# A change to a kernel

A Trainium2 kernel in Tile. Each change is traced through the code before it is run; then its result is given, and at the end why.

## The inputs

From the reference program:

~~~python
D_MODEL = 1024
BATCH = 1
SEQ = 1024
DEPTH = 2
HEAD_DIM = 64
SWA_HEADS = 6
SWA_KV_HEADS = 2
SWA_GROUP = SWA_HEADS // SWA_KV_HEADS
WINDOW = 128
POOL_WINDOWS = (2, 4, 8, 16)
POOL_GROUP_DIM = 64
POOL_DIM = POOL_GROUP_DIM * len(POOL_WINDOWS)
MLA_HEADS = 6
Q_LORA = 256
KV_LORA = 128
QK_NOPE = 64
QK_ROPE = 32
V_HEAD = 64
QK_HEAD = QK_NOPE + QK_ROPE
ROPE_THETA = 10000.0
Q_BLOCK = 128
N_BUCKETS = 32
MAX_DISTANCE = 128
SWA_Q_DIM = SWA_HEADS * HEAD_DIM
SWA_KV_DIM = SWA_KV_HEADS * HEAD_DIM
MLA_OUT_DIM = MLA_HEADS * V_HEAD
IN_SPLITS = (SWA_Q_DIM, SWA_KV_DIM, SWA_KV_DIM, POOL_DIM, Q_LORA, KV_LORA, QK_ROPE)
IN_DIM = sum(IN_SPLITS)
MIX_DIM = SWA_Q_DIM + POOL_DIM + MLA_OUT_DIM
D_FF = -(-8 * D_MODEL // (3 * 256)) * 256
EPS = 1e-6
kernel_name = "hybrid_swa_pool_mla_block"
_drawn_inputs = setup_inputs
def setup_inputs(seed: int = 0) -> dict:
    key = jax.random.key(seed)
    ks = iter(jax.random.split(key, 32))
    f32 = jnp.float32
    def dense(shape, fan_in):
        return jax.random.normal(next(ks), shape, f32) * fan_in ** -0.5
    def gain(shape):
        return 1.0 + 0.02 * jax.random.normal(next(ks), shape, f32)
    x = jax.random.normal(next(ks), (BATCH, SEQ, D_MODEL), f32)
    offsets = jax.random.randint(next(ks), (BATCH, 1), 0, 4096, dtype=jnp.int32)
    positions = offsets + jnp.arange(SEQ, dtype=jnp.int32)[None, :]
    return {
        "x": x,
        "positions": positions,
        "rel_bias": 0.5 * jax.random.normal(next(ks), (N_BUCKETS, SWA_HEADS), f32),
        "attn_norm": gain((DEPTH, D_MODEL)),
        "w_in": dense((DEPTH, D_MODEL, IN_DIM), D_MODEL),
        "swa_q_gain": gain((DEPTH, HEAD_DIM)),
        "swa_k_gain": gain((DEPTH, HEAD_DIM)),
        "swa_sinks": 0.5 * jax.random.normal(next(ks), (DEPTH, SWA_HEADS), f32),
        "pool_w": dense((DEPTH, len(POOL_WINDOWS), POOL_GROUP_DIM, POOL_GROUP_DIM), POOL_GROUP_DIM),
        "pool_scale": gain((DEPTH, POOL_DIM)),
        "mla_q_a_gain": gain((DEPTH, Q_LORA)),
        "mla_w_qb": dense((DEPTH, Q_LORA, MLA_HEADS * QK_HEAD), Q_LORA),
        "mla_kv_a_gain": gain((DEPTH, KV_LORA)),
        "mla_w_kvb": dense((DEPTH, KV_LORA, MLA_HEADS * (QK_NOPE + V_HEAD)), KV_LORA),
        "mla_q_nope_gain": gain((DEPTH, QK_NOPE)),
        "mla_q_rope_gain": gain((DEPTH, QK_ROPE)),
        "mla_k_nope_gain": gain((DEPTH, QK_NOPE)),
        "mla_k_rope_gain": gain((DEPTH, QK_ROPE)),
        "w_out": dense((DEPTH, MIX_DIM, D_MODEL), MIX_DIM),
        "ffn_norm": gain((DEPTH, D_MODEL)),
        "w_gate": dense((DEPTH, D_MODEL, D_FF), D_MODEL),
        "w_up": dense((DEPTH, D_MODEL, D_FF), D_MODEL),
        "w_down": dense((DEPTH, D_FF, D_MODEL), D_FF),
    }
def setup_inputs(seed=0):
    import zlib
    import numpy as np
    out = dict(_drawn_inputs(seed))
    spreads = {}
    factors = {'attn_norm': 4.373,
     'swa_q_gain': 8.0,
     'swa_k_gain': 8.0,
     'swa_sinks': 64.0,
     'pool_scale': 4.764,
     'mla_q_a_gain': 8.0,
     'mla_kv_a_gain': 8.0,
     'mla_q_nope_gain': 8.0,
     'mla_q_rope_gain': 8.0,
     'mla_k_nope_gain': 8.0,
     'mla_k_rope_gain': 8.0,
     'ffn_norm': 3.028}
    for name, (base, spread) in spreads.items():
        noise = np.random.default_rng([zlib.crc32(name.encode()), seed]).standard_normal(out[name].shape)
        drawn = base * np.exp(spread * noise) if base else spread * noise
        out[name] = __import__('jax').numpy.asarray(drawn.astype(out[name].dtype))
    for name, factor in factors.items():
        out[name] = (out[name] * factor).astype(out[name].dtype)
    return out
~~~

## The kernel

This version passes the check below. Parts that the changes do not touch are left out, as marked.

~~~python
import decimal
from contextlib import ExitStack, nullcontext
from itertools import chain
import numpy as np
import concourse.bass as bass
import concourse.tile as tile
from concourse import mybir
from concourse._compat import with_exitstack
F32 = mybir.dt.float32
F32R = mybir.dt.float32r
I32 = mybir.dt.int32
BF16 = mybir.dt.bfloat16
AF = mybir.ActivationFunctionType
ALU = mybir.AluOpType
AX = mybir.AxisListType
PSUM = bass.MemoryType.PSUM
DRAM = bass.MemoryType.DRAM
P = 128
S = 1024
D = 1024
NT = S // P
KT = D // P
IN = 1312
FF = 2816
NF = FF // P
DEPTH = 2
EPS = 1e-6
NEG = -1.0e30
TWO_PI = 6.283185307179586
@with_exitstack
def trunk(ctx: ExitStack, tc: tile.TileContext, A, out):
    nc = tc.nc
    ve, sc, gp, te, sy = nc.vector, nc.scalar, nc.gpsimd, nc.tensor, nc.sync
    def pool(stack, name, bufs=1, space=None, side=None):
        kw = {}
        if space is not None:
            kw["space"] = space
        if side is not None:
            kw["side"] = side
        if space != DRAM:
            kw["reuse_waits"] = "tile"
        return stack.enter_context(tc.tile_pool(name=name, bufs=bufs, **kw))
    def f(ap):
        return ap.bitcast(F32)
    def split(hi, lo, src):
        sc.copy(hi, src)
        ve.tensor_tensor(out=lo, in0=src, in1=f(hi), op=ALU.subtract)
    def mm3(dst, terms, first=True, last=True):
        n = len(terms)
        for i, (a, b) in enumerate(terms):
            te.matmul(dst, a, b, start=first and i == 0, stop=last and i == n - 1)
    def bcast(row, n):
        return row.unsqueeze(0).to_broadcast([P, n])
    cst = pool(ctx, "cst")
    dram = pool(ctx, "dram", space=DRAM)
    ident = cst.tile([P, P], F32, name="ident")
    nhalf = cst.tile([P, 32], F32, name="nhalf")
    gp.memset(nhalf, -0.5)
    cmask = cst.tile([P, P], F32R, name="cmask")
    identr = cst.tile([P, P], F32R, name="identr")
    invc = cst.tile([P, 2, 16], F32, name="invc")
    sinks = cst.tile([P, DEPTH, 6], F32, name="sinks")
    pscale = cst.tile([P, DEPTH, 2], F32, name="pscale")
    gq = cst.tile([P, DEPTH], F32, name="gq")
    gk = cst.tile([P, DEPTH], F32, name="gk")
    gm = cst.tile([P, DEPTH], F32, name="gm")
    gmk = cst.tile([P, DEPTH], F32, name="gmk")
    bias = cst.tile([P, 6, 256], F32, name="bias")
    cosT = cst.tile([P, NT, 16], F32, name="cosT")
    sinT = cst.tile([P, NT, 16], F32, name="sinT")
    krr = cst.tile([P, NT, 32], F32, name="krr")
    rc = cst.tile([P, NT, 2], F32, name="rc")
    rn = cst.tile([P, NT], F32, name="rn")
    xm = cst.tile([P, NT, KT, P], F32, name="xm")
# ... lines 75 to 78 left out
    xres = dram.tile([S, D], F32, name="xres")
    for l in range(DEPTH):
        xsrc = A["x"][0] if l == 0 else xres
        G = dict(
            ident=ident, xm=xm, xrow=xrow, krr=krr, rc=rc, cosT=cosT, sinT=sinT, bias=bias, sinks=sinks,
            pscale=pscale, invc=invc, nhalf=nhalf, gq=gq, gm=gm, cmask=cmask, identr=identr, rn=rn, xsrc=xsrc, dram=dram)
        phase1(nc, tc, A, l, pool, split, f, bcast, G, (gq, gk, gmk, dram) if l == 0 else None)
        phase2(nc, tc, A, l, pool, split, f, bcast, G)
        phase34(nc, tc, A, l, pool, split, f, bcast, G, xres, out)
def rstd_of(nc, ms, n, nhalf):
    nc.gpsimd.tensor_scalar(out=ms, in0=ms, scalar1=EPS, scalar2=None, op0=ALU.add)
    nc.gpsimd.tensor_tensor(out=ms, in0=ms, in1=nhalf[:, 0:n], op=ALU.pow)
    return ms
def rope(nc, pl, side, dst, src, tabs, t, heads, eng):
    C, Sn = tabs
    sh = [P, heads, 16]
    full = [P, heads, 32]
    a = pl.tile([P, 6, 32], F32, name="ropea", tag="ropea" + side)[:, 0:heads]
    b = pl.tile([P, 6, 32], F32, name="ropeb", tag="ropeb" + side)[:, 0:heads]
    eng.tensor_tensor(out=a, in0=src, in1=C[:, t].unsqueeze(1).to_broadcast(full), op=ALU.mult)
    eng.tensor_tensor(out=b[:, :, 0:16], in0=src[:, :, 16:32],
                      in1=Sn[:, t, 0:16].unsqueeze(1).to_broadcast(sh), op=ALU.mult)
    eng.tensor_tensor(out=b[:, :, 16:32], in0=src[:, :, 0:16],
                      in1=Sn[:, t, 16:32].unsqueeze(1).to_broadcast(sh), op=ALU.mult)
    eng.tensor_tensor(out=dst, in0=a, in1=b, op=ALU.add)
def tables(nc, tc, load, A, bcast, early, one, ps, kr5, G, more):
# ... lines 105 to 107 left out
    rel = one.tile([P, 6], F32, name="rel")
    gp.memset(rel, NEG)
    sy.dma_start(rel[0:32], A["rel_bias"])
    hot = one.tile([P, 512], F32, name="hot", tag="qk")[:, 0:384]
    sy.dma_start(hot[0:33], A["hot"])
    flip = one.tile([P, 4, 128], F32, name="flip", tag="dup")
    sy.dma_start(flip[:, 0], A["flip"])
    acc = ps.tile([P, 512], F32, name="po")
# ... lines 116 to 118 left out
    rows = dram.tile([6, 384], F32, name="rows")
    sy.dma_start(rows.rearrange("h (a b) -> h a b", a=3), vec)
    base = rows[0:6, 0:256]
    T = kr5.bitcast(F32).rearrange("p a b c -> p (a b c)")
# ... lines 123 to 125 left out
    for i in range(3):
        acc = ps.tile([P, 512], F32, name="po")
        c = slice(512 * i, 512 * i + 512)
        te.matmul(acc, flip[:, 0], T[:, c], start=True, stop=True)
        sc.copy(b2[:, c], acc)
    with tc.issue_after(load.ins):
# ... lines 132 to 141 left out
        mask = one.tile([P, P], F32, name="mask", tag="ub")
# ... lines 143 to 150 left out
    slots = [early.tile([P, 4, NT, 16], F32, name="rr", tag="raw", bufs=5) for _ in range(5)]
# ... lines 152 to 158 left out
    def tmp():
        return free.pop(0)
    def rnd(src, scale):
        a = tmp()
        ve.tensor_scalar(out=a, in0=src, scalar1=scale, scalar2=None, op0=ALU.mult)
        ve.tensor_scalar(out=a, in0=a, scalar1=MAGIC, scalar2=None, op0=ALU.add)
        ve.tensor_scalar(out=a, in0=a, scalar1=MAGIC, scalar2=None, op0=ALU.subtract)
        return a
    def fma(x, k, y, o=None):
        o = tmp() if o is None else o
        ve.scalar_tensor_tensor(out=o, in0=x, scalar=float(k), in1=y, op0=ALU.mult, op1=ALU.add)
        return o
    def cut(v, bits):
        m = 2.0 ** bits
        return float(np.floor(v * m) / m)
    MAGIC = float(3 << 22)
# ... lines 175 to 189 left out
    for p in (p1, p2, p3):
        fma(n0, -p, a0, a0)
    turns = None
    for cnt, sz in ((n2, 2 ** 20), (n1, 2 ** 10)):
        fr = (decimal.Decimal(sz) / pi2) % 1
        ch = cut(float(fr), 11)
        cl = float(np.float32(float(fr - decimal.Decimal(ch))))
        big = tmp()
        ve.tensor_scalar(out=big, in0=cnt, scalar1=ch, scalar2=None, op0=ALU.mult)
        whole = rnd(big, 1.0)
        ve.tensor_tensor(out=big, in0=big, in1=whole, op=ALU.subtract)
        fma(cnt, cl, big, big)
        if turns is None:
            turns = big
        else:
            ve.tensor_tensor(out=turns, in0=turns, in1=big, op=ALU.add)
    tw = rnd(turns, 1.0)
    ve.tensor_tensor(out=turns, in0=turns, in1=tw, op=ALU.subtract)
    r = fma(turns, TWO_PI, a0)
    LIM = 3.1415925
    free = [n2, n1, n0, a1] + free
    def wrap(v):
        up, dn = tmp(), tmp()
        ve.tensor_scalar(out=up, in0=v, scalar1=float(np.pi), scalar2=None, op0=ALU.is_gt)
        ve.tensor_scalar(out=dn, in0=v, scalar1=-float(np.pi), scalar2=None, op0=ALU.is_lt)
        fma(up, -TWO_PI, v, v)
        fma(dn, TWO_PI, v, v)
        ve.tensor_scalar(out=up, in0=v, scalar1=LIM, scalar2=-LIM, op0=ALU.min, op1=ALU.max)
        return up
    rs = tmp()
    s = wrap(r)
    sc.activation(sinT, s, AF.Sin)
    ve.tensor_scalar(out=rs, in0=r, scalar1=float(np.pi / 2), scalar2=None, op0=ALU.add)
    c = wrap(rs)
    sc.activation(cosT, c, AF.Sin)
def phase1(nc, tc, A, l, pool, split, f, bcast, G, setup):
    ve, sc, gp, te, sy = nc.vector, nc.scalar, nc.gpsimd, nc.tensor, nc.sync
    cosT, sinT = G["cosT"], G["sinT"]
    ident, xm, xrow, krr = G["ident"], G["xm"], G["xrow"], G["krr"]
    with ExitStack() as ph:
        early = pool(ph, f"p1e_{l}")
# ... lines 231 to 236 left out
        ps_mm = pool(ph, f"p1mm_{l}", bufs=2, space=PSUM)
        ps_sc = pool(ph, f"p1sc_{l}", bufs=2, space=PSUM)
        ps_th = pool(ph, f"p1th_{l}", bufs=1, space=PSUM)
        ps_ta = pool(ph, f"p1ta_{l}", bufs=1, space=PSUM)
        ps_tp = pool(ph, f"p1tp_{l}", bufs=1, space=PSUM)
        ps_o = pool(ph, f"p1o_{l}", bufs=1, space=PSUM)
        gn = early.tile([P, KT], F32, name="gn")
        with tc.high_priority() if l == 0 else nullcontext():
            sy.dma_start(gn, A["attn_norm"][l].rearrange("(k p) -> p k", p=P))
        gkr = ev.tile([P, 32], F32, name="gkr")
        sy.dma_start(gkr, bcast(A["mla_k_rope_gain"][l], 32))
        wB = [[wp.tile([P, IN - 512], F32R, name=f"wb{i}{k}") for k in range(KT)] for i in range(2)]
        wA = [[wp.tile([P, 512], F32R, name=f"wa{i}{k}") for k in range(KT)] for i in range(2)]
        def wcol(i, k, c0, n):
            return wA[i][k][:, c0 : c0 + n] if c0 < 512 else wB[i][k][:, c0 - 512 : c0 - 512 + n]
        hTs, rows = {}, {}
        behind = []
        def head(t):
            junk = early.tile([P, D], BF16, name="junk")
            ms = early.tile([P, 1], F32, name="ms1", bufs=3)
            sc.activation(junk, xrow[t], AF.Square, scale=1.0 / 32.0, accum_out=ms)
            rows[t] = rstd_of(nc, ms, 1, G["nhalf"])
            hT = hTs[t] = hp.tile([P, 2, KT, P], F32R, name="hT")
            for h in range(2):
                tp = ps_th.tile([P, 4, P], F32, name="th")
                for j in range(4):
                    te.transpose(tp[:, j], xm[:, t, 4 * h + j], ident)
                split(hT[:, 0, 4 * h : 4 * h + 4], hT[:, 1, 4 * h : 4 * h + 4], tp)
        with tc.high_priority() if l == 0 else nullcontext():
            if l == 0:
                head(0)
            for i, (c0, n) in enumerate(((0, 512), (512, 400), (912, 400))):
                for k in range(KT):
                    raw = early.tile([P, 512], F32, name="raw", bufs=5)[:, 0:n]
                    load = sy.dma_start(raw, A["w_in"][l, k * P : (k + 1) * P, c0 : c0 + n])
                    hi, lo = wcol(0, k, c0, n), wcol(1, k, c0, n)
                    g = gn[:, k : k + 1]
                    sc.activation(hi, raw, AF.Copy, scale=g)
                    ve.scalar_tensor_tensor(out=lo, in0=raw, scalar=g, in1=f(hi), op0=ALU.mult, op1=ALU.subtract)
                if l == 0 and i == 1:
                    sy.dma_start(xrow[1], A["x"][0, P : 2 * P, :])
        kr5 = one.tile([P, 2, 2, 3 * P], F32R, name="kr5")
# ... lines 279 to 283 left out
        pwr = two.tile([P, 264 * 3], F32, name="pwr", tag="Pt")[:, 0:256].rearrange("p (a b) -> p a b", a=2)
# ... lines 285 to 288 left out
        pwh = one.tile([P, 2, P], F32R, name="pwh")
        pwl = one.tile([P, 2, P], F32R, name="pwl")
        split(pwh, pwl, pwr)
        vprev = None
        uprev = None
        for t in range(NT):
            if t not in hTs:
                with tc.issue_after(behind[t - 2].ins) if l == 0 and t > 1 else nullcontext():
                    head(t)
            hT, r = hTs[t], rows[t]
            def proj(c0, n):
                acc = ps_mm.tile([P, 512], F32, name="acc")
                for k in range(KT):
                    hi, lo = wcol(0, k, c0, n), wcol(1, k, c0, n)
                    te.matmul(acc[:, 0:n], hT[:, 0, k], hi, start=k == 0, stop=False)
                    te.matmul(acc[:, 0:n], hT[:, 0, k], lo, start=False, stop=False)
                    te.matmul(acc[:, 0:n], hT[:, 1, k], hi, start=False, stop=k == KT - 1)
                return acc
            slot = 1 + t % 2
            acc = proj(0, 512)
            qk = ev.tile([P, 512], F32, name="qk")
            behind.append(sc.activation(qk, acc, AF.Copy, scale=r))
            sq = ev.tile([P, 8, 64], F32, name="sq")
            sc.activation(sq.rearrange("p a b -> p (a b)"), qk, AF.Square, scale=0.125)
            ms8 = three.tile([P, 8], F32, name="ms8")
            ve.tensor_reduce(ms8, sq, AX.X, ALU.add)
            r8 = rstd_of(nc, ms8, 8, G["nhalf"])
            qs = two.tile([P, 6, P], F32R, name="qs")
            gqc = G["gq"][:, l : l + 1]
            for b in range(2):
                dup = ev.tile([P, 4, 2, 64], F32, name="dup")
# ... lines 320 to 323 left out
                tp = ps_ta.tile([P, 4, P], F32, name="ta")
                for j in range(4):
                    te.transpose(tp[:, j], dup[:, j].rearrange("p a c -> p (a c)"), ident)
                nq = 4 if b == 0 else 2
                dst = qs[:, 4 * b : 4 * b + nq]
                sc.activation(dst, tp[:, 0:nq], AF.Copy, scale=gqc)
                ve.scalar_tensor_tensor(
                    out=dst[64:128], in0=tp[64:128, 0:nq], scalar=gqc[64:128], in1=f(dst[64:128]),
                    op0=ALU.mult, op1=ALU.subtract)
            kc = slice(slot * P, slot * P + P)
            split(kr5[:, 0, :, kc], kr5[:, 1, :, kc], tp[:, 2:4])
            if slot == 2:
                gp.tensor_copy(kr5[:, :, :, 0:P], f(kr5[:, :, :, 2 * P : 3 * P]))
            acc = proj(512, 512)
            vt = three.tile([P, 2, 2, 64], F32R, name="vt")
# ... lines 339 to 342 left out
            ub = ev.tile([P, 256], F32, name="ub")
            sc.activation(ub, acc[:, 128:384], AF.Copy, scale=r)
            ms4 = three.tile([P, 4], F32, name="ms4")
            cn = ev.tile([P, 416], F32, name="cn")
# ... lines 347 to 349 left out
            jk = ev.tile([P, 256], F32, name="jk")
            for i, (c0, n) in enumerate(((0, 256), (256, 128), (384, 32))):
                sc.activation(jk[:, 0:n], cn[:, c0 : c0 + n], AF.Square, scale=float(n) ** -0.5,
                              accum_out=ms4[:, i : i + 1])
            r3 = rstd_of(nc, ms4[:, 0:3], 3, G["nhalf"])
            gp.tensor_copy(G["rc"][:, t], r3[:, 0:2])
            krn = ev.tile([P, 32], F32, name="krn")
            ve.scalar_tensor_tensor(out=krn, in0=cn[:, 384:416], scalar=r3[:, 2:3], in1=gkr, op0=ALU.mult, op1=ALU.mult)
            kt = ev.tile([P, 4, 16], F32, name="kt")
            for i, (a, tb) in enumerate(((0, cosT), (16, sinT), (0, sinT), (16, cosT))):
                gp.tensor_tensor(out=kt[:, i], in0=krn[:, a : a + 16], in1=tb[:, t], op=ALU.mult)
            gp.tensor_tensor(out=krr[:, t, 0:16], in0=kt[:, 0], in1=kt[:, 1], op=ALU.subtract)
            gp.tensor_tensor(out=krr[:, t, 16:32], in0=kt[:, 2], in1=kt[:, 3], op=ALU.add)
            tp = ps_ta.tile([P, 4, P], F32, name="ta")
            for j in range(3):
                te.transpose(tp[:, j], cn[:, j * P : (j + 1) * P], ident)
            sc.copy(xm[:, t, 5:8], tp[:, 0:3])
            if t % 2 == 0:
                uT = two.tile([P, 2, 16 + 2 * P], F32, name="uT")
                if t == 0:
                    gp.memset(uT[:, :, 0:16], 0.0)
                else:
                    gp.tensor_copy(uT[:, :, 0:16], uprev[:, :, 2 * P : 2 * P + 16])
            tp = ps_ta.tile([P, 4, P], F32, name="ta")
            for j in range(2):
                te.transpose(tp[:, j], ub[:, j * P : (j + 1) * P], ident)
            c0 = 16 + (t % 2) * P
            sc.copy(uT[:, :, c0 : c0 + P], tp[:, 0:2])
            if t % 2 == 1:
                W = 16 + 2 * P
                for k in range(2):
                    u = uT[:, k]
                    sa = one.tile([P, W], F32, name="sa")
                    sb = one.tile([P, W], F32, name="sb")
                    gp.tensor_tensor(out=sa[:, 1:W], in0=u[:, 1:W], in1=u[:, 0 : W - 1], op=ALU.add)
                    if k == 1:
                        gp.tensor_tensor(out=sb[:, 3:W], in0=sa[:, 3:W], in1=sa[:, 1 : W - 2], op=ALU.add)
                        gp.tensor_tensor(out=sa[:, 7:W], in0=sb[:, 7:W], in1=sb[:, 3 : W - 4], op=ALU.add)
                    st = 3 if k == 0 else 15
                    hs = (st + 1) // 2
                    gp.tensor_tensor(out=sb[64:128, st:W], in0=sa[64:128, st:W],
                                     in1=sa[64:128, st - hs : W - hs], op=ALU.add)
                    dd = one.tile([P, 2 * P], F32, name="dd")
                    for g, src in ((2 * k, sa), (2 * k + 1, sb)):
                        p0 = 64 * (g % 2)
                        pr = slice(p0, p0 + 64)
                        wv = 1.0 / (2 << g)
                        ve.scalar_tensor_tensor(
                            out=dd[pr], in0=src[pr, 16:W], scalar=wv, in1=u[pr, 16:W],
                            op0=ALU.mult, op1=ALU.subtract)
                        if t == 1:
                            hd = one.tile([P, 16], F32, name="hd")
                            gp.tensor_tensor(out=hd[pr], in0=src[pr, 16:32], in1=G["invc"][pr, k], op=ALU.mult)
                            gp.tensor_tensor(out=dd[pr, 0:16], in0=hd[pr], in1=u[pr, 16:32], op=ALU.subtract)
                    dh = one.tile([P, 2 * P], F32R, name="dh")
                    dl = one.tile([P, 2 * P], F32R, name="dl")
                    split(dh, dl, dd)
                    po = ps_o.tile([P, 512], F32, name="po")
                    te.matmul(po[:, 0 : 2 * P], pwh[:, k], dh, start=True, stop=False)
                    te.matmul(po[:, 0 : 2 * P], pwh[:, k], dl, start=False, stop=False)
                    te.matmul(po[:, 0 : 2 * P], pwl[:, k], dh, start=False, stop=True)
                    sc.activation(xm[:, t - 1 : t + 1, 3 + k], po[:, 0 : 2 * P].rearrange("p (a b) -> p a b", a=2),
                                  AF.Copy, scale=G["pscale"][:, l, k : k + 1])
                uprev = uT
            k0 = (slot - 1) * P if t else slot * P
            nk = 256 if t else 128
            mx = three.tile([P, 6], F32, name="mx")
            sm = three.tile([P, 6], F32, name="sm")
            for g in range(2):
                gs = slice(3 * g, 3 * g + 3)
                Pt = two.tile([P, 3, 264], F32, name="Pt")
                gp.tensor_copy(Pt[:, :, nk : nk + 1], G["sinks"][:, l, gs].unsqueeze(2))
                for i0, ni in ((0, 2), (2, 1)):
                    s = ps_sc.tile([P, 2, 256], F32, name="s")
# ... lines 424 to 427 left out
                    h0 = 3 * g + i0
                    ve.tensor_tensor(out=Pt[:, i0 : i0 + ni, 0:nk], in0=s[:, 0:ni, 0:nk],
                                     in1=G["bias"][:, h0 : h0 + ni, 256 - nk : 256], op=ALU.add)
                ve.tensor_reduce(mx[:, gs], Pt[:, :, 0 : nk + 1], AX.X, ALU.max, negate=True)
                for i in range(3):
                    h = 3 * g + i
                    sc.activation(Pt[:, i, 0 : nk + 1], Pt[:, i, 0 : nk + 1], AF.Exp, bias=mx[:, h : h + 1],
                                  accum_out=sm[:, h : h + 1])
                ve.reciprocal(sm[:, gs], sm[:, gs])
                for i in range(3):
                    h = 3 * g + i
                    sc.activation(Pt[:, i, 0:nk], Pt[:, i, 0:nk], AF.Copy, scale=sm[:, h : h + 1])
                po = ps_o.tile([P, 512], F32, name="po")
                nb = nk // P
                for b in range(nb):
                    tp = ps_tp.tile([P, 4, P], F32, name="tp")
                    for i in range(3):
                        te.transpose(tp[:, i], Pt[:, i, b * P : (b + 1) * P], ident)
                    pT = two.tile([P, 2, 3, P], F32R, name="pT")
                    split(pT[:, 0], pT[:, 1], tp[:, 0:3])
                    vv = (vt if b == nb - 1 else vprev)[:, g].rearrange("p a d -> p (a d)")
                    te.matmul(po[:, 0:384], vv, pT[:, 0].rearrange("p a b -> p (a b)"), start=b == 0, stop=False)
                    te.matmul(po[:, 0:384], vv, pT[:, 1].rearrange("p a b -> p (a b)"), start=False, stop=b == nb - 1)
                ob = one.tile([P, 384], F32, name="ob")
                sc.copy(ob[0:64], po[64:128, 0:384])
                ve.tensor_tensor(out=xm[64 * g : 64 * g + 64, t, 0:3], in0=po[0:64, 0:384].rearrange("p (a b) -> p a b", a=3),
                                 in1=ob[0:64].rearrange("p (a b) -> p a b", a=3), op=ALU.add)
            vprev = vt
def phase2(nc, tc, A, l, pool, split, f, bcast, G):
    ve, sc, gp, te, sy = nc.vector, nc.scalar, nc.gpsimd, nc.tensor, nc.sync
    ident, xm, krr = G["ident"], G["xm"], G["krr"]
    gm = G["gm"][0:96, l : l + 1]
    with ExitStack() as ph:
        gw = pool(ph, f"p2g2_{l}", bufs=2)
        late = pool(ph, f"p2e_{l}")
        two = pool(ph, f"p2b_{l}", bufs=2)
        four = pool(ph, f"p2d_{l}", bufs=4)
        tmp = pool(ph, f"p2t_{l}")
        one = pool(ph, f"p2_{l}")
        kv = [pool(ph, f"p2kv_{l}")]
        fst = ExitStack()
        fill = pool(fst, f"p2f_{l}")
        st = ExitStack()
        ps_g = pool(st, f"p2g_{l}", space=PSUM)
        ps_sc = pool(st, f"p2sc_{l}", bufs=2, space=PSUM)
        ps_tp = pool(st, f"p2tp_{l}", bufs=2, space=PSUM)
        ps_o = pool(st, f"p2o_{l}", space=PSUM)
        qbh = one.tile([P, 2, 576], F32R, name="qbh")
        qbl = one.tile([P, 2, 576], F32R, name="qbl")
        kvh = one.tile([P, 768], F32R, name="kvh")
        kvl = one.tile([P, 768], F32R, name="kvl")
        gc = one.tile([P, 3], F32, name="gc")
        sy.dma_start(gc[:, 0:2], A["mla_q_a_gain"][l].rearrange("(k p) -> p k", p=P))
        sy.dma_start(gc[:, 2:3], A["mla_kv_a_gain"][l].rearrange("(k p) -> p k", p=P))
        def wsplit(hi, lo, src, d, g):
            hi, lo = (x.rearrange("p (h d) -> p h d", d=d) for x in (hi, lo))
            sc.activation(hi, src, AF.Copy, scale=g)
            ve.scalar_tensor_tensor(out=lo, in0=src, scalar=g, in1=f(hi), op0=ALU.mult, op1=ALU.subtract)
        for a in range(2):
            raw = gw.tile([P, 576], F32, name="rawkv", tag="kqn" + "ab"[a])
            sy.dma_start(raw[:, 0:384], A["mla_w_kvb"][l, :, 384 * a : 384 * a + 384])
            w = raw[:, 0:384].rearrange("p (h d) -> p h d", h=3)
            for b in range(2):
                c = slice(384 * b + 192 * a, 384 * b + 192 * a + 192)
                wsplit(kvh[:, c], kvl[:, c], w[:, :, 64 * b : 64 * b + 64], 64, gc[:, 2:3])
        for k in range(2):
            raw = gw.tile([P, 576], F32, name="rawqb", tag="kqn" + "ab"[k])
# ... lines 495 to 499 left out
        def room(a):
            kTs.append([[kv[a].tile([P, 3, 512], F32R, name=f"kT{i}{b}") for b in range(2)] for i in range(2)])
            vT.extend(kv[a].tile([P, 6, 2, 64], F32R, name=f"vT{t}") for t in range(4))
        room(0)
        def kT(i, h, c0, n):
            return kTs[c0 // 512][i][h // 3][0:96, h % 3, c0 % 512 : c0 % 512 + n]
        q2 = {}
        g32 = one.tile([P, 32], F32, name="g32")
# ... lines 508 to 512 left out
        C = one.tile([P, NT, 32], F32, name="C")
        Sn = one.tile([P, NT, 32], F32, name="Sn")
        gp.tensor_tensor(out=C[:, :, 0:16], in0=cosT, in1=g1, op=ALU.mult)
        gp.tensor_tensor(out=C[:, :, 16:32], in0=cosT, in1=g2, op=ALU.mult)
        gp.tensor_tensor(out=Sn[:, :, 0:16], in0=sinT, in1=g2, op=ALU.mult)
        gp.tensor_scalar(out=Sn[:, :, 0:16], in0=Sn[:, :, 0:16], scalar1=-1.0, scalar2=None, op0=ALU.mult)
        gp.tensor_tensor(out=Sn[:, :, 16:32], in0=sinT, in1=g1, op=ALU.mult)
        def gen(t):
            ts = slice(t % 4 * P, t % 4 * P + P)
            kth = kTs[t // 4]
            side = "ab"[t % 2]
            rq, rkv = G["rc"][:, t, 0:1], G["rc"][:, t, 1:2]
            ch = tmp.tile([P, 3, P], F32R, name="ch", tag="ch" + side)
            cl = tmp.tile([P, 3, P], F32R, name="cl", tag="cl" + side)
            split(ch, cl, xm[:, t, 5:8])
            qT = q2[t] = [four.tile([P, 6, P], F32R, name=f"qT{i}") for i in range(2)]
            def prod(kts, wh, wl, c0, n):
                acc = ps_g.tile([P, 512], F32, name="acc", tag="g" + side)
                for j, k in enumerate(kts):
                    e = j == len(kts) - 1
                    w = slice(c0, c0 + n)
                    te.matmul(acc[:, 0:n], ch[:, k], wh(k)[:, w], start=j == 0, stop=False)
                    te.matmul(acc[:, 0:n], ch[:, k], wl(k)[:, w], start=False, stop=False)
                    te.matmul(acc[:, 0:n], cl[:, k], wh(k)[:, w], start=False, stop=e)
                return acc
            ms = gw.tile([P, 18], F32, name="ms18", tag="ms" + side)
            def raw_head(dst, acc, n, d, c0, r):
                sq = tmp.tile([P, 384], F32, name="sq2", tag="sq2" + side)
                sc.activation(dst, acc[:, 0:n].rearrange("p (h d) -> p h d", h=6), AF.Copy, scale=r)
                sc.activation(sq[:, 0:n].rearrange("p (h d) -> p h d", h=6), dst, AF.Square, scale=float(d) ** -0.5)
                ve.tensor_reduce(ms[:, c0 : c0 + 6], sq[:, 0:n].rearrange("p (h d) -> p h d", h=6), AX.X, ALU.add)
            def normed(dst, c0, d):
                gp.tensor_tensor(out=dst, in0=dst, in1=ms[:, c0 : c0 + 6].unsqueeze(2).to_broadcast([P, 6, d]), op=ALU.mult)
            kn = gw.tile([P, 6, 96], F32, name="kn", tag="kqn" + side)
# ... lines 547 to 552 left out
            qn = gw.tile([P, 6, 96], F32, name="qn", tag="kqn" + side)
# ... lines 554 to 556 left out
            qr = tmp.tile([P, 6, 32], F32, name="qr", tag="qr" + side)
# ... lines 558 to 569 left out
            for b in range(2):
                hs = slice(3 * b, 3 * b + 3)
                tp = ps_g.tile([P, 512], F32, name="tp", tag="g" + side)
                for j in range(3):
                    te.transpose(tp[0:96, j * P : (j + 1) * P], kn[:, 3 * b + j], ident)
                src = tp[0:96, 0:384].rearrange("p (h c) -> p h c", h=3)
                split(kth[0][b][0:96, :, ts], kth[1][b][0:96, :, ts], src)
            yield 1
            for b in range(2):
                hs = slice(3 * b, 3 * b + 3)
                tp = ps_g.tile([P, 512], F32, name="tp", tag="g" + side)
                for j in range(3):
                    te.transpose(tp[0:96, j * P : (j + 1) * P], qn[:, 3 * b + j], ident)
                src = tp[0:96, 0:384].rearrange("p (h c) -> p h c", h=3)
                dh = qT[0][0:96, hs]
                dl = qT[1][0:96, hs]
                sc.activation(dh, src, AF.Copy, scale=gm)
                ve.scalar_tensor_tensor(out=dl, in0=src, scalar=gm, in1=f(dh), op0=ALU.mult, op1=ALU.subtract)
        def attn(s, heads):
            qTs = [q2[2 * s], q2[2 * s + 1]]
            for h in heads:
                Ps = []
                for j in range(2):
                    t = 2 * s + j
                    valid = (t + 1) * P
                    mx = four.tile([P, 2], F32, name="mx")
                    sm = four.tile([P, 2], F32, name="sm")
                    Pt = four.tile([P, S], F32, name="Pt", bufs=5)
                    qh = qTs[j][0][0:96, h]
                    ql = qTs[j][1][0:96, h]
                    wide = ps_sc.tile([P, 1024], F32, name="ss") if s == 3 else None
                    outs = []
                    for i, c0 in enumerate(range(0, valid, 512)):
                        n = min(512, valid - c0)
                        if s == 3:
                            o = wide[:, c0 : c0 + n]
                        else:
                            o = ps_sc.tile([P, 512], F32, name="ss")[:, 0:n]
                            outs.append((o, c0, n))
                        te.matmul(o, qh, kT(0, h, c0, n), start=True, stop=False)
                        if c0 + n == valid:
                            te.matmul(o[:, n - P : n], G["identr"], G["cmask"], start=False, stop=False)
                        te.matmul(o, qh, kT(1, h, c0, n), start=False, stop=False)
                        te.matmul(o, ql, kT(0, h, c0, n), start=False, stop=True)
                        if s < 3:
                            ve.tensor_reduce(mx[:, i : i + 1], o, AX.X, ALU.max, negate=True)
                    if s == 3:
                        outs = [(wide[:, 0:valid], 0, valid)]
                        ve.tensor_reduce(mx[:, 0:1], outs[0][0], AX.X, ALU.max, negate=True)
                    if len(outs) == 2:
                        ve.tensor_tensor(out=mx[:, 0:1], in0=mx[:, 0:1], in1=mx[:, 1:2], op=ALU.min)
                    for i, (o, c0, n) in enumerate(outs):
                        sc.activation(Pt[:, c0 : c0 + n], o, AF.Exp, bias=mx[:, 0:1], accum_out=sm[:, i : i + 1])
                    if len(outs) == 2:
                        ve.tensor_tensor(out=sm[:, 0:1], in0=sm[:, 0:1], in1=sm[:, 1:2], op=ALU.add)
                    sm = sm[:, 0:1]
                    ve.reciprocal(sm, sm)
                    if j == 0:
                        gp.tensor_scalar(out=Pt[:, 0:valid], in0=Pt[:, 0:valid], scalar1=sm, scalar2=None, op0=ALU.mult)
                    else:
                        sc.activation(Pt[:, 0:valid], Pt[:, 0:valid], AF.Copy, scale=sm)
                    Ps.append(Pt)
                po = ps_o.tile([P, 512], F32, name="po")
                for c in range(s + 1):
                    tp = ps_tp.tile([P, 512], F32, name="tp")
                    items = [(a, j) for a in range(2) for j in range(2) if not (c == s and a == 1 and j == 0)]
                    for i, (a, j) in enumerate(items):
                        k = 2 * c + a
                        te.transpose(tp[:, i * P : (i + 1) * P], Ps[j][:, k * P : (k + 1) * P], ident)
                    n = len(items) * P
                    pT = two.tile([P, 2, 512], F32R, name="pT")
                    split(pT[:, 0, 0:n], pT[:, 1, 0:n], tp[:, 0:n])
                    for a in range(2):
                        k = 2 * c + a
                        vv = vT[k][:, h].rearrange("p a d -> p (a d)")
                        o = po[:, 256 - min(256, n - 256 * a) : 256]
                        r = slice(256 * a, min(256 * a + 256, n))
                        te.matmul(o, vv, pT[:, 0, r], start=k == 0, stop=False)
                        te.matmul(o, vv, pT[:, 1, r], start=False, stop=k == 2 * s + 1)
                ob = late.tile([P, 256], F32, name="ob")
                sc.copy(ob[0:64], po[64:128, 0:256])
                r0 = 64 * (h % 2)
                ve.tensor_tensor(
                    out=xm[r0 : r0 + 64, 2 * s : 2 * s + 2, 5 + h // 2],
                    in0=po[0:64, 0:256].rearrange("p (a b) -> p a b", a=2),
                    in1=ob[0:64].rearrange("p (a b) -> p a b", a=2), op=ALU.add)
        def both(s):
            streams = [gen(2 * s), gen(2 * s + 1)] if s < 4 else []
            while streams:
                for g in list(streams):
                    if next(g, None) is None:
                        streams.remove(g)
                yield 1
        xp = [G["dram"].tile([P, D], F32, name=f"xp{l}{t}") for t in range(NT)]
        def rows(raw, k, c):
            if k < 3:
                sy.dma_start(raw[0:64], A["w_out"][l, 64 * k : 64 * k + 64, c])
                sy.dma_start(raw[64:128], A["w_out"][l, 64 * k + 192 : 64 * k + 256, c])
            else:
                sy.dma_start(raw, A["w_out"][l, k * P : (k + 1) * P, c])
        def outmm(po, mh, ml, wo, nk):
            for k in range(nk):
                wh, wl = wo[k]
                te.matmul(po, mh[:, k], wh, start=k == 0, stop=False)
                te.matmul(po, mh[:, k], wl, start=False, stop=False)
                te.matmul(po, ml[:, k], wh, start=False, stop=k == nk - 1)
        def early_out():
            for n in range(2):
                c = slice(512 * n, 512 * n + 512)
                wo = []
                for k in range(5):
                    raw = fill.tile([P, 512], F32, name="raw3", bufs=2)
                    rows(raw, k, c)
                    w = fill.tile([P, 2, 512], F32R, name=f"wo{k}")
                    split(w[:, 0], w[:, 1], raw)
                    wo.append((w[:, 0], w[:, 1]))
                for t in range(NT):
                    xt = fill.tile([P, 512], F32, name="xt", bufs=3)
                    sy.dma_start(xt, G["xsrc"][t * P : (t + 1) * P, c])
                    mh = fill.tile([P, 2, 5, P], F32R, name="mh")
                    split(mh[:, 0], mh[:, 1], xm[:, t, 0:5])
                    po = ps_sc.tile([P, 512], F32, name="po3", bufs=1)
                    outmm(po, mh[:, 0], mh[:, 1], wo, 5)
                    ve.tensor_tensor(out=xt, in0=xt, in1=po, op=ALU.add)
                    sy.dma_start(xp[t][:, c], xt)
        def late_out():
            spots = [(four, "qT0", 4), (four, "qT1", 4)] * 2 + [(gw, "kqna", 2), (gw, "kqnb", 2)] * 2
            spots = [(p.tile([P, 512], F32R, name="wot", tag=tag, bufs=b)) for p, tag, b in spots]
            for tag in ("qbh", "qbl"):
                w = one.tile([P, 2, 512], F32R, name="wot", tag=tag)
                spots += [w[:, 0], w[:, 1]]
            wo = {}
            for k in range(3):
                for n in range(2):
                    raw = one.tile([P, 512], F32, name="raw3", tag=("kvh", "kvl")[n])
                    rows(raw, 5 + k, slice(512 * n, 512 * n + 512))
                    wo[n, k] = spots.pop(0), spots.pop(0)
                    split(wo[n, k][0], wo[n, k][1], raw)
            for t in range(NT):
                side = "ab"[t % 2]
                mh = tmp.tile([P, 3, P], F32R, name="ch", tag="ch" + side)
                ml = tmp.tile([P, 3, P], F32R, name="cl", tag="cl" + side)
                split(mh, ml, xm[:, t, 5:8])
                row = G["xrow"][t]
                sy.dma_start(row, xp[t])
                for n in range(2):
                    c = slice(512 * n, 512 * n + 512)
                    po = (ps_f if t < 6 else ps_tp).tile([P, 512], F32, name="tp")
                    outmm(po, mh, ml, [wo[n, k] for k in range(3)], 3)
                    ve.tensor_tensor(out=row[:, c], in0=row[:, c], in1=po, op=ALU.add)
                junk = one.tile([P, D], BF16, name="junk2", tag=("kvh", "kvl")[t % 2])
                ms = G["rn"][:, t : t + 1]
                sc.activation(junk, row, AF.Square, scale=1.0 / 32.0, accum_out=ms)
                rstd_of(nc, ms, 1, G["nhalf"])
        for _ in both(0):
            pass
        for s in range(4):
            if s == 1:
                with tc.high_priority(offset=-3000):
                    early_out()
                fst.close()
                kv.append(pool(ph, f"p2kw_{l}"))
                room(1)
            nxt = both(s + 1)
            for h in range(6):
                attn(s, (h,))
# ... lines 736 to 738 left out
            if s == 1:
                st.close()
                st = ExitStack()
                ps_g = pool(st, f"p2gr_{l}", space=PSUM)
                ps_sc = pool(st, f"p2scr_{l}", bufs=3, space=PSUM)
                ps_tp = pool(st, f"p2tpr_{l}", bufs=2, space=PSUM)
                ps_o = pool(st, f"p2or_{l}", space=PSUM)
            if s == 2:
                st.close()
                ps_sc = pool(ph, f"p2sd_{l}", bufs=2, space=PSUM)
                ps_f = pool(ph, f"p2fq_{l}", space=PSUM)
                ps_tp = pool(ph, f"p2tq_{l}", bufs=2, space=PSUM)
                ps_o = pool(ph, f"p2q_{l}", space=PSUM)
        late_out()
def phase34(nc, tc, A, l, pool, split, f, bcast, G, xres, out):
    ve, sc, gp, te, sy = nc.vector, nc.scalar, nc.gpsimd, nc.tensor, nc.sync
    ident, xm, xrow, xsrc = G["ident"], G["xm"], G["xrow"], G["xsrc"]
    last = l == DEPTH - 1
    with ExitStack() as ph:
        keep = pool(ph, f"p34_{l}", side="right")
        hT = keep.tile([P, 2, KT, S], F32R, name="hT2")
        wr = pool(ph, f"p4r_{l}", bufs=4)
        gt = pool(ph, f"p4t_{l}", bufs=3)
        wd = pool(ph, f"p4d_{l}", bufs=3)
        sg = pool(ph, f"p4s_{l}", bufs=2)
        wg = pool(ph, f"p4g_{l}", bufs=4)
        ps_gu = pool(ph, f"p4gu_{l}", bufs=5, space=PSUM)
        ps_d = pool(ph, f"p4dn_{l}", bufs=3, space=PSUM)
        gn = wd.tile([P, 2, D], F32, name="gn2", tag="wdn")[:, 0]
        sy.dma_start(gn, bcast(A["ffn_norm"][l], D))
        def norm(ts):
            for i, t in enumerate(ts):
                if i % 2 == 0:
                    xn2 = gt.tile([P, 2, S], F32, name="xn", tag="gT")
                xn = xn2[:, i % 2]
                ve.scalar_tensor_tensor(out=xn, in0=xrow[t], scalar=G["rn"][:, t : t + 1], in1=gn,
                                        op0=ALU.mult, op1=ALU.mult)
                for h in range(2):
                    tp = ps_d.tile([P, 4, P], F32, name="tp", tag="dn")
                    for j in range(4):
                        k = 4 * h + j
                        te.transpose(tp[:, j], xn[:, k * P : (k + 1) * P], ident)
                    ks, c = slice(4 * h, 4 * h + 4), slice(t * P, (t + 1) * P)
                    split(hT[:, 0, ks, c], hT[:, 1, ks, c], tp)
        def weights(f0):
            ws = []
            for nm in ("w_gate", "w_up"):
                raw = wr.tile([P, KT, P], F32, name="raw4")
                sy.dma_start(raw, A[nm][l, :, f0 * P : (f0 + 1) * P].rearrange("(k p) c -> p k c", p=P))
                w = wg.tile([P, 2, KT, P], F32R, name="wgu")
                split(w[:, 0], w[:, 1], raw)
                ws.append(w)
            raw = wr.tile([P, KT, P], F32, name="raw4")
            sy.dma_start(raw, A["w_down"][l, f0 * P : (f0 + 1) * P, :].rearrange("p (k c) -> p k c", c=P))
            w = wd.tile([P, 2, D], F32R, name="wdn")
            split(w[:, 0].rearrange("p (k c) -> p k c", c=P), w[:, 1].rearrange("p (k c) -> p k c", c=P), raw)
            return ws[0], ws[1], w
        def gate(ws, gT, n):
            c = slice(512 * n, 512 * n + 512)
            accs = []
            for w in ws[0:2]:
                acc = ps_gu.tile([P, 512], F32, name="gu")
# ... lines 801 to 805 left out
            sl = sg.tile([P, 512], F32, name="sl")
            sc.activation(sl, accs[0], AF.Silu)
            ve.tensor_tensor(out=sl, in0=sl, in1=accs[1], op=ALU.mult)
            split(gT[:, 0, c], gT[:, 1, c], sl)
        def gateup(f0):
            ws = weights(f0)
            gT = gt.tile([P, 2, S], F32R, name="gT")
            for n in range(2):
                gate(ws, gT, n)
            return gT, ws[2]
        def first():
            norm(range(0, 4))
            w0 = weights(0)
            gT0 = gt.tile([P, 2, S], F32R, name="gT")
            gate(w0, gT0, 0)
            norm(range(4, 8))
            w1 = weights(1)
            gT1 = gt.tile([P, 2, S], F32R, name="gT")
            gate(w1, gT1, 0)
            gate(w0, gT0, 1)
            gate(w1, gT1, 1)
            return [(gT0, w0[2]), (gT1, w1[2])]
        def down(items, final):
            for t in range(NT):
                for n in range(2):
                    c = slice(512 * n, 512 * n + 512)
                    ts = slice(t * P, (t + 1) * P)
                    acc = ps_d.tile([P, 512], F32, name="dn")
                    m = len(items)
                    for i, (gT, w) in enumerate(items):
                        te.matmul(acc, gT[:, 0, ts], w[:, 0, c], start=i == 0, stop=False)
                        te.matmul(acc, gT[:, 0, ts], w[:, 1, c], start=False, stop=False)
                        te.matmul(acc, gT[:, 1, ts], w[:, 0, c], start=False, stop=i == m - 1)
                    ve.tensor_tensor(out=xrow[t][:, c], in0=xrow[t][:, c], in1=acc, op=ALU.add)
                if final:
                    dst = out[0] if last else xres
                    sy.dma_start(dst[t * P : (t + 1) * P, :], xrow[t])
        ready = first()
# ... lines 844 to 848 left out
_INS = [
# ... lines 850 to 854 left out
def _constants():
    ident = np.eye(P, dtype=np.float32)
    i = np.arange(P)
    cmask = np.where(i[None, :] <= i[:, None], 0.0, -(2.0 ** 100)).astype(np.float32)
    invc = np.zeros((P, 2, 16), np.float32)
    for g in range(4):
# ... lines 861 to 865 left out
    for j in range(384):
        dist = 255 - j
        if 0 <= dist < 128:
            if dist < 16:
                b = dist
            else:
                v = np.log(np.float32(dist) / np.float32(16)) / np.float32(np.log(8.0)) * np.float32(16)
                b = min(16 + int(v), 31)
            hot[b, j] = 1.0
        else:
            hot[32, j] = 1.0
    return {"ident": ident, "flip": ident[::-1].copy(), "cmask": cmask, "invc": invc, "invf": invf, "hot": hot}
def kernel(**inputs):
# ... lines 879 to 884 left out
    for name, a in vals.items():
        arrays[f"in_{name}_dram"] = a
        aps[name] = nc.dram_tensor(
            f"in_{name}_dram", a.shape, mybir.dt.from_np(a.dtype), kind="ExternalInput"
        ).ap()
    o = nc.dram_tensor("out_0_dram", (1, S, D), F32, kind="ExternalOutput").ap()
# ... lines 891 to 895 left out
~~~

## The check

Each version is built for the chip and then run in the instruction-level simulator with its race detector on. The run must end, and the outputs must be finite and agree with the reference within bounds. A version can fail by a data race, a semaphore race, a deadlock, NaN or inf, wrong values, a read of memory that it has not written, or a refusal by the build. The simulator fills memory that was never written with NaN and refuses most reads of bytes that still belong to an earlier tile. Tile gives a tile its slot at its first write; tiles of one tag take their slots in the order in which the code first writes them, while other ready work may be reordered; a deadlock over slots is found when the kernel is built.

## Change 1, to the kernel above

~~~diff
--- before.py
+++ after.py
@@ -757,11 +757,11 @@
     with ExitStack() as ph:
         keep = pool(ph, f"p34_{l}", side="right")
         hT = keep.tile([P, 2, KT, S], F32R, name="hT2")
-        wr = pool(ph, f"p4r_{l}", bufs=4)
+        wr = pool(ph, f"p4r_{l}", bufs=3)
         gt = pool(ph, f"p4t_{l}", bufs=3)
         wd = pool(ph, f"p4d_{l}", bufs=3)
         sg = pool(ph, f"p4s_{l}", bufs=2)
-        wg = pool(ph, f"p4g_{l}", bufs=4)
+        wg = pool(ph, f"p4g_{l}", bufs=3)
         ps_gu = pool(ph, f"p4gu_{l}", bufs=5, space=PSUM)
         ps_d = pool(ph, f"p4dn_{l}", bufs=3, space=PSUM)
         gn = wd.tile([P, 2, D], F32, name="gn2", tag="wdn")[:, 0]
~~~

### Trace

1. The diff has two hunks of one line each, both in `phase34`.
 - `wr = pool(..., bufs=3)`: the tag `raw4`, a [P, KT, P] F32 staging tile (8*128*4 = 4096 bytes per partition), goes from four slots to three.
 - `wg = pool(..., bufs=3)`: the tag `wgu`, a [P, 2, KT, P] F32R tile (8192 bytes per partition), goes from four slots to three.
 - No shape, index, PSUM pool or instruction changes. SBUF use falls by 12 KiB per partition, so space needs no sum.

2. `raw4`. Each `weights(f0)` call writes three of them by `sy.dma_start(raw, ...)`: gate, up, down. Each is read only by its own `split` (a ScalarE copy and a VectorE subtract) and is then released. With three slots, `weights(0)` takes slots 0, 1, 2. `weights(1)` takes them again, each once the matching split of `weights(0)` has run. Can those splits be blocked by something later? In `weights(0)` their outputs are `wgu` #1, `wgu` #2 and a `wdn`. The first two have free slots. `wd` has three slots, for `gn2` (under `tag="wdn"`), wdn0 and wdn1, so the third is free as well. By itself the three-slot `wr` only shortens prefetch.

3. `wgu`, first trip. `first()` runs `w0 = weights(0)`, which writes `wgu` #1 (w0 gate, slot 0) and #2 (w0 up, slot 1). `w1 = weights(1)` writes #3 (w1 gate, slot 2) and #4 (w1 up). With four slots #4 had its own. With three it needs the slot of #1, the earliest that can come free.

4. When is #1 released? Its readers are the matmuls of `gate(w0, gT0, 0)` and, later, `gate(w0, gT0, 1)`, since `gate` loops `for w in ws[0:2]`. The order written in `first()` is: `gate(w0, gT0, 0)`, `norm(range(4, 8))`, `weights(1)`, `gate(w1, gT1, 0)`, `gate(w0, gT0, 1)`, `gate(w1, gT1, 1)`. So #1 is still to be read by `gate(w0, gT0, 1)`, which stands after `gate(w1, gT1, 0)`, the first user of #4. Slot #2 is no way out, because w0 up is read by the same later call.

5. Could the scheduler run `gate(w0, gT0, 1)` ahead of `gate(w1, gT1, 0)`? Its operands do not depend on w1: hT columns 512 to 1023 come from `norm(range(4, 8))`, and gT0 already has its slot. Ready work may be reordered, so data dependences alone would allow it. The accumulators must be tested too. Each `gate` takes two `gu` tiles from `ps_gu` (`bufs=5`), one per weight:
 - `gate(w0, gT0, 0)`: gu 1, 2
 - `gate(w1, gT1, 0)`: gu 3, 4
 - `gate(w0, gT0, 1)`: gu 5, 6
 - `gate(w1, gT1, 1)`: gu 7, 8

 The matmul lines inside `gate` are left out; the printed `for w in ws[0:2]:` with a fresh `acc` per w, and `accs[0]` and `accs[1]` consumed as Silu input and multiplier, show one accumulator per weight.

6. Tiles of one tag are first written in code order. Thus gu 5 (w0 gate, half 1) may not be first written before gu 4 (w1 up, half 0). A fifth bank is free for gu 5, yet the order holds it. Following the chain: gu 4's first matmul needs `wgu` #4 written; #4 needs the slot of #1; #1 is released after the matmuls into gu 5; gu 5's first write comes after gu 4's. The chain closes on itself. The `sl` tiles in `sg` keep the same order, but the cycle stands without them.

7. Does anything loosen the cycle? gu 3 can be written, since w1 gate sits in slot 2, but that releases no `wgu` slot: w1 gate is read again by `gate(w1, gT1, 1)`. All three resident tiles therefore have readers behind gu 4. `reuse_waits="tile"` governs how reuse is awaited and cannot release a tile whose readers have not been issued.

8. Remaining trips. `gateup(f0)` calls `weights` and then both halves in succession, so at most two `wgu` tiles are needed together and three slots serve. The loop lines following `first()` are left out; they play no part in the cycle. It arises at l = 0, before any `down`.

9. Weighing. The `wr` reduction is harmless. The `wg` reduction leaves `first()` needing four live weight tiles with three slots, and the tag order of `gu` bars the one reordering that would free a slot. Nothing runs before this is met, as slots are settled at build. The forecast is a deadlock over slots, reported by the build.

Verdict before the run: it deadlocks (chance of passing: 4 in 100).

### Result

The version deadlocked.

~~~text
DeadlockException: Deadlock detected!
Tile wgu_5726 (needed by I-5727, InstTensorCopy from kernel.py::46) is waiting for a slot of tag 'wgu' (without tag= or offset=, a tile's tag is its name) of pool 'p4g_0' (bufs=3); all of that tag's slots are held by wgu_5588, wgu_5593, wgu_5721.
Tile raw4_5910 (needed by I-5911, InstDMACopy from kernel.py::792) is waiting for a slot of tag 'raw4' (without tag= or offset=, a tile's tag is its name) of pool 'p4r_0' (bufs=3); all of that tag's slots are held by raw4_5724, raw4_5900, raw4_5905.
Tile dn_6050 (needed by I-6051, InstMatmult from kernel.py::836) is waiting for a slot of tag 'dn' (without tag= or offset=, a tile's tag is its name) of pool 'p4dn_0' (bufs=3); all of that tag's slots are held by dn_6026, dn_6034, dn_6042.
If the tiles on a line above must be live at the same time, raise bufs= for their tag or give some of them another tag.
  line 891, in kernel: with tile.TileContext(nc, schedule_with_timeline_sim=True) as tc:
~~~

## Trying a fix

Steps 4 and 6 name this cycle. `wgu_5726` (w1 up) waits for `wgu_5588` or `wgu_5593` (w0) or `wgu_5721` (w1 gate). The `raw4` and `dn` lines are backlog. A repair must put w0's last reader before w1 up's first; reordering `first()` keeps `bufs=3`.

~~~diff
--- before.py
+++ after.py
@@ -822,6 +822,6 @@
             w1 = weights(1)
             gT1 = gt.tile([P, 2, S], F32R, name="gT")
+            gate(w0, gT0, 1)
             gate(w1, gT1, 0)
-            gate(w0, gT0, 1)
             gate(w1, gT1, 1)
             return [(gT0, w0[2]), (gT1, w1[2])]
~~~

With `gate(w0, gT0, 1)` first, its two `gu` tiles become numbers 3 and 4 and need neither `w1` weight. Both w0 `wgu` tiles then come free, so w1 up gets a slot before `gate(w1, gT1, 0)`. The order of `gT` first writes, the arithmetic and the space total are unchanged. Later trips need two `wgu` tiles each. The remaining risk is the left-out loop, where three `raw4` slots could expose another wait, though each is freed by its own `split`. Chance of passing: 94 in 100.

The patched version passed the check.

The run confirms that the reordered `first()` cures the fault with three slots in both pools; the patched version was not run on a chip. It gives up the order that let w1's half 0 go before w0's half 1, and no part of the change. "A repair must put w0's last reader before w1 up's first" is too strong: a fourth `wgu` slot also avoids the wait. Calling `dn` backlog rests on left-out loop lines.

## Why change 1 failed

The deciding rule comes from the stated check: tiles of one tag are first written in code order, so the fifth `gu` tile may not precede the fourth, and the w0 weights stay in use behind it. Before the change `wg` had `bufs=4`, so all four weight tiles of `first()` could be live at once and that order did no harm.

On a chip. The build stops while the instructions are being ordered, so no program exists and nothing reaches a chip.

The trace in hindsight. The forecast was right. One statement is false, without consequence: step 1 speaks of two hunks of one line each, where the diff prints one hunk with two changed lines. Step 8's "before any `down`" holds for the order of the code only: `dn_6050` is first written in `down`, and the even spacing of the numbers suggests that the three `dn` tiles holding slots belong to it too, so some of its matmuls were already placed when the build stopped. Steps 6 and 7 decided it, and they hold: step 6 closes the chain, and step 7 shuts the way out, since the half-1 readers of #1, #2 and #3 are gu 5, 6 and 7. Recounted, the tiles are 4096 and 8192 bytes, the saving is 12 KiB, and four `wgu` tiles meet three slots.

The first run settles the holders of `wgu` and, by the pool's name, that it happens at l = 0. Step 5 inferred one accumulator per weight while the matmul lines in `gate` are left out; the pass of the patched version, which only swaps two `gate` calls, fits that. Step 9's view that the `wr` cut is harmless is borne out in the patched version, which keeps `wr` at 3. With the old order and `wg` at 4 it is not run.

To carry over. When `bufs` of a weight tag is lowered, count the tiles still to be read at the point of widest interleaving, here two weight pairs across two halves in `first()`, and check whether the first-write order of the accumulator tag forbids the reordering that would free one early. If it does, the calls can be reordered in the code itself.
